# A change to a kernel

A Trainium2 kernel in Tile. Each change is traced through the code before it is run; then its result is given, and at the end why.

## The inputs

From the reference program:

~~~python
D_MODEL = 1024
BATCH = 1
SEQ = 512
DEPTH = 1
SSM_HEADS = 16
SSM_HEAD_DIM = 64
SSM_WIDTH = SSM_HEADS * SSM_HEAD_DIM
SSM_GROUPS = 2
SSM_STATE = 128
SSM_CONV = 4
SSM_CHUNK = 256
SSM_CONV_WIDTH = SSM_WIDTH + 2 * SSM_GROUPS * SSM_STATE
MLA_HEADS = 8
MLA_Q_RANK = 384
MLA_KV_RANK = 256
MLA_NOPE_DIM = 128
MLA_ROPE_DIM = 64
MLA_V_DIM = 128
MLA_WIDTH = MLA_HEADS * MLA_V_DIM
MIX_WIDTH = SSM_WIDTH + MLA_WIDTH
ATTN_BLOCK = 128
ROPE_THETA = 10000.0
IN_SPLITS = (SSM_WIDTH, SSM_CONV_WIDTH, SSM_HEADS, MLA_Q_RANK, MLA_KV_RANK, MLA_ROPE_DIM)
IN_WIDTH = sum(IN_SPLITS)
PEER_HEADS = 8
PEER_N_KEYS = 128
PEER_N_EXPERTS = PEER_N_KEYS ** 2
PEER_HALF_DIM = 128
PEER_TOPK = 16
PEER_TOKEN_BLOCK = 128
DEEPNORM_ALPHA = (2.0 * DEPTH) ** 0.25
DEEPNORM_BETA = (8.0 * DEPTH) ** -0.25
NORM_EPS = 1e-5
kernel_name = 'hybrid_ssd_mla_peer_block'
~~~

The reference program's inputs, by name, type and shape:

~~~text
x: float32 [1, 512, 1024]
ln_in_g: float32 [1024]
ln_in_b: float32 [1024]
w_in: float32 [1, 1024, 3280]
conv_w: float32 [1, 4, 1536]
conv_b: float32 [1, 1536]
dt_bias: float32 [1, 16]
a_log: float32 [1, 16]
d_skip: float32 [1, 16]
ssm_norm_g: float32 [1, 1024]
q_norm_g: float32 [1, 384]
w_q_b: float32 [1, 384, 1536]
kv_norm_g: float32 [1, 256]
w_kv_b: float32 [1, 256, 2048]
w_out: float32 [1, 2048, 1024]
ln_mix_g: float32 [1, 1024]
ln_mix_b: float32 [1, 1024]
w_query: float32 [1, 1024, 2048]
sub_keys: float32 [1, 8, 2, 128, 128]
u_table: float32 [1, 16384, 1024]
v_table: float32 [1, 16384, 1024]
ln_ffn_g: float32 [1, 1024]
ln_ffn_b: float32 [1, 1024]
~~~

## The kernel

This version passes the check below. Parts that the changes do not touch are left out, as marked.

~~~python
import math
from contextlib import ExitStack
import numpy as np
import concourse.bass as bass
import concourse.tile as tile
from concourse import mybir
from concourse._compat import with_exitstack
F32 = mybir.dt.float32
F32R = mybir.dt.float32r
F16 = mybir.dt.float16
BF16 = mybir.dt.bfloat16
I32 = mybir.dt.int32
U32 = mybir.dt.uint32
AF = mybir.ActivationFunctionType
OP = mybir.AluOpType
AX = mybir.AxisListType
PSUM = bass.MemoryType.PSUM
DRAM = bass.MemoryType.DRAM
S = 512
D = 1024
NB = 4
EPS = 1e-5
ALPHA = 2.0 ** 0.25
NEG = -1.0e30
SCALE = 192.0 ** -0.5
NT = 384
LEAD = 29
GSC = 2.0 ** 14
C_TRI, C_PQ, C_DK, C_RK = [i * 128 for i in range(4)]
C_COS = 512
C_SIN = C_COS + 512
C_END = C_SIN + 512
S_NT, S_NU, S_IO, S_IA, S_END = 0, 128, 256, 384, 640
P_CW, P_CB, P_LG, P_LB, P_QG, P_KG, P_SG, P_END = 0, 48, 60, 68, 76, 79, 81, 89
DBG = {}
@with_exitstack
def tile_block(ctx: ExitStack, tc: tile.TileContext, I, out):
    nc = tc.nc
    ctx.enter_context(tc.manual_schedule())
    V, A, T, G = nc.vector, nc.scalar, nc.tensor, nc.gpsimd
    opened = []
    def dump(name, ap):
        if name in DBG:
            nc.sync.dma_start(DBG[name], ap)
    def pool(name, bufs=1, **kw):
        p = tc.alloc_tile_pool(name=name, bufs=bufs, **kw)
        opened.append(p)
        return p
    def close(*ps):
        for p in ps:
            opened.remove(p)
            p.release()
    def mm3(ps, lh, ll, rh, rl, start, stop):
        T.matmul(ps, lh, rh, start=start, stop=False)
        T.matmul(ps, lh, rl, start=False, stop=False)
        T.matmul(ps, ll, rh, start=False, stop=stop)
    class Stream:
        def __init__(self, p, name, srcs, shape, raw=2, la=1, lo=None):
            self.lo = lo or (lambda n: V)
            self.p, self.name, self.srcs, self.shape, self.rawb, self.la = p, name, srcs, shape, raw, la
            self.raw, self.w, self.nl, self.ns = {}, {}, 0, 0
        def loads(self, m):
            while self.nl < min(m, len(self.srcs)):
                t = self.p.tile(self.shape, F32, name=self.name + "r", bufs=self.rawb)[:, :self.srcs[self.nl].shape[-1]]
                nc.sync.dma_start(t, self.srcs[self.nl])
                self.raw[self.nl] = t
                self.nl += 1
        def splits(self, m):
            while self.ns < min(m, len(self.srcs)):
# ... lines 70 to 73 left out
                h = self.p.tile(self.shape, F32R, name=self.name + "h", bufs=self.la + 1)[:, :w]
                l = self.p.tile(self.shape, F32R, name=self.name + "l", bufs=self.la + 1)[:, :w]
# ... lines 76 to 80 left out
        def get(self, n):
            self.w.pop(n - 1, None)
            self.splits(n + 1 + self.la)
            return self.w[n]
    def rsqrt(p, v, shape, tag):
        a = p.tile(shape, F32, name=tag + "a", bufs=2)
        b = p.tile(shape, F32, name=tag + "b", bufs=2)
        y = p.tile(shape, F32, name=tag + "y", bufs=2)
        V.tensor_scalar(a.bitcast(U32), v.bitcast(U32), 1, None, op0=OP.logical_shift_right)
        V.tensor_scalar(y.bitcast(U32), a.bitcast(U32), -1.0, float(0x5F3759DF), op0=OP.mult, op1=OP.add)
        for _ in range(3):
            V.scalar_tensor_tensor(a, y, -0.5, y, op0=OP.mult, op1=OP.mult)
            V.tensor_tensor(b, a, v, op=OP.mult)
            V.scalar_tensor_tensor(y, b, 1.5, y, op0=OP.add, op1=OP.mult)
        return y
    def norm_stats(p, t, tag):
        st = p.tile([128, 2, 6], F32, name=tag + "st", bufs=2)
        mv = p.tile([128, 2], F32, name=tag + "mv", bufs=2)
        ve = p.tile([128, 1], F32, name=tag + "ve", bufs=2)
        for i in range(2):
            V.bn_stats(st[:, i], t[:, i * 512:(i + 1) * 512])
        V.bn_aggr(mv, st.rearrange("p a b -> p (a b)"))
        V.tensor_scalar(ve, mv[:, 1:2], EPS, None, op0=OP.add)
        return mv, rsqrt(p, ve, [128, 1], tag)
    cst = pool("cst")
    cs2 = pool("cs2", side="right")
    C = cs2.tile([128, C_END], F32, name="C")
    PAR = cs2.tile([128, P_END], F32, name="PAR")
    HR = cs2.tile([128, 48], F32, name="HR")
    ident = cst.tile([128, 128], F32, name="ident")
    iotaE = cst.tile([128, 128, 8], F16, name="iotaE")
    iaE = cst.tile([128, 16, 16], F16, name="iaE")
# ... lines 113 to 115 left out
    idb = cs2.tile([128, 128], BF16, name="idb")
    nt4 = cs2.tile([128, 4, 128], BF16, name="nt4")
    nub = cs2.tile([128, 128], BF16, name="nub")
    ones = cs2.tile([128, 128], F32, name="ones")
    def rows(t, i):
        nc.sync.dma_start(t, bass.AP(tensor=I["rows"].tensor, offset=I["rows"].offset + i * D,
                                       ap=[[0, 128], [D, 2], [1, D]]))
    dram = pool("dram", space=DRAM)
    xsp = dram.tile([NB, 128, D], F32, name="xsp")
    gsp = dram.tile([NT // 64, 128, 128, 64], F32, name="gsp")
    wst = pool("wst")
    hp = pool("hp")
    HH = hp.tile([128, 8, S], F32R, name="HH")
    HL = hp.tile([128, 8, S], F32R, name="HL")
    xres = pool("xres")
    XH = xres.tile([128, NB, D], F32, name="XH")
    lat = pool("lat", side="right")
# ... lines 133 to 136 left out
    pa = lambda: psA.tile([128, 512], F32, name="pa")
    pb = lambda: psB.tile([128, 512], F32, name="pb")
    zt = ssd.tile([128, NB, D], F32, name="zt")
    lnp = pool("lnp")
    items, lo_eng = [], []
    def plan(srcs, eng=None):
        items.extend(srcs)
        lo_eng.extend([eng or V] * len(srcs))
    wo_ = [I["wo"][k] for k in range(16)]
    wqn_ = [I["wqn"][k * 128:(k + 1) * 128, e * 1024:(e + 1) * 1024] for e in range(2) for k in range(8)]
    ut_ = [I["ut"][i] for i in range(128)]
    plan([I["wf"][i] for i in range(13)] + [I["wz"][i] for i in range(8)] + [I["wf"][i] for i in range(13, 18)])
    plan([I["wqkv"][p][:, o:o + n] for p in range(4) for o, n in ((0, 896), (896, 640), (1536, 640))])
    plan(wo_)
    plan(wo_[:4])
    plan(wqn_, G)
    plan(wo_[4:], G)
    plan(wo_)
    plan([I["wqr"][m] for m in range(16)], G)
    plan(ut_[:LEAD], G)
    plan(wqn_, G)
    plan(ut_[LEAD:])
    win = Stream(wst, "wi", items, [128, 1024], raw=2, lo=lambda n: lo_eng[n])
    cnt = [0]
    def item():
        cnt[0] += 1
        return win.get(cnt[0] - 1)
    for b in range(NB):
        nc.sync.dma_start(XH[:, b], I["x"][b * 128:(b + 1) * 128, :])
# ... lines 166 to 169 left out
    C0 = lnp.tile([128, S_END], F32, name="C0")
# ... lines 171 to 175 left out
    mv4 = lnp.tile([128, NB, 2], F32, name="mv4")
    ve4 = lnp.tile([128, NB], F32, name="ve4")
    for b in range(NB):
        st6 = lnp.tile([128, 2, 6], F32, name="st6", bufs=2)
# ... lines 180 to 184 left out
    nm4 = lnp.tile([128, NB], F32, name="nm4")
# ... lines 186 to 192 left out
    for k in range(8):
        ps = pa() if k % 2 else pb()
        for b in range(NB):
            T.transpose(ps[:, b * 128:(b + 1) * 128], XH[:, b, k * 128:(k + 1) * 128], ident)
        ht = lnp.tile([128, S], F32, name="ht", bufs=2)
        A.activation(ht, ps, AF.Identity, bias=PAR[:, P_LB + k:P_LB + k + 1], scale=PAR[:, P_LG + k:P_LG + k + 1])
# ... lines 199 to 205 left out
    for b in range(NB):
        G.tensor_tensor(XH[:, b], XH[:, b], zt[:, 0], op=OP.mult)
        G.tensor_tensor(XH[:, b], XH[:, b], zt[:, 1], op=OP.add)
        G.dma_start(xsp[b], XH[:, b])
    close(lnp)
    xs = ssd.tile([128, NB, D], F32, name="xs")
    btok = ssd.tile([128, NB, 2, 128], F32, name="btok")
    bcT = ssd.tile([128, 4, S], F32, name="bcT")
    kd = lat.tile([128, S], F32, name="kd")
    qlh = lat.tile([128, 3, S], F32R, name="qlh")
    qll = lat.tile([128, 3, S], F32R, name="qll")
    kvh = lat.tile([128, 2, S], F32R, name="kvh")
    kvl = lat.tile([128, 2, S], F32R, name="kvl")
    kpe = [lat.tile([128, S], F32R, name=f"kpe{i}") for i in range(4)]
    wk = pool("wk")
    def proj(i):
        h, l = item()
        h = h.rearrange("p (k c) -> p k c", k=8)
        l = l.rearrange("p (k c) -> p k c", k=8)
        ps = pa()
        for k in range(8):
            mm3(ps, h[:, k], l[:, k], HH[:, k], HL[:, k], k == 0, k == 7)
        return ps
    cu, co = {}, {}
    def conv_a(i, ps):
        c = i - 1
        u = wk.tile([128, S + 3], F32, name="cu", bufs=2)
        a = wk.tile([128, S], F32, name="ca", bufs=3)
        V.memset(u[:, 0:3], 0.0)
        A.activation(u[:, 3:], ps, AF.Copy)
        w = lambda t: PAR[:, P_CW + c * 4 + t:P_CW + c * 4 + t + 1]
        V.tensor_scalar(a, u[:, 0:S], w(0), PAR[:, P_CB + c:P_CB + c + 1], op0=OP.mult, op1=OP.add)
        for t in range(1, 4):
            V.scalar_tensor_tensor(a, u[:, t:t + S], w(t), a, op0=OP.mult, op1=OP.add)
        cu[i] = a
    def conv_b(i):
        a = cu.pop(i)
        if i <= 4:
            o = bcT[:, i - 1]
        else:
            o = wk.tile([128, S], F32, name="co", bufs=2)
        A.activation(o, a, AF.Silu)
        co[i] = o
    def conv_c(i):
        o = co.pop(i)
        if i in (3, 4):
            return
        ps = pb()
        for c in range(NB):
            T.transpose(ps[:, c * 128:(c + 1) * 128], o[:, c * 128:(c + 1) * 128], ident)
        pv = ps.rearrange("p (c t) -> p c t", c=NB)
        if i <= 2:
            A.activation(btok[:, :, i - 1, :], pv, AF.Copy)
        else:
            A.activation(xs[:, :, (i - 5) * 128:(i - 4) * 128], pv, AF.Copy)
    dtt = ssw.tile([128, NB, 16], F32, name="dtt")
    nac = ssw.tile([128, NB, 16], F32, name="nac")
    eac = ssw.tile([128, NB, 16], F32, name="eac")
    dec_s = ssw.tile([128, NB, 16], F32, name="decs")
    cdec = ssw.tile([128, NB, 16], F32, name="cdec")
    aa = ssw.tile([128, NB, 16], F32, name="aa")
    ssq = ssw.tile([128, NB], F32, name="ssq")
    def dt_prep():
        ps = pb()
        for c in range(NB):
            T.transpose(ps[:, c * 16:(c + 1) * 16], kd[64:80, c * 128:(c + 1) * 128], ident[64:80, 64:80])
        t = [ssw.tile([128, NB, 16], F32, name=f"dp{i}") for i in range(5)]
        nA = ssw.tile([128, 16], F32, name="nA")
# ... lines 274 to 280 left out
        V.tensor_scalar(d, e, 2.0, None, op0=OP.add)
        V.reciprocal(r, d)
        V.tensor_tensor(e, e, r, op=OP.mult)
        V.tensor_tensor(d, e, e, op=OP.mult)
# ... lines 285 to 288 left out
        V.scalar_tensor_tensor(r, r, 2.0, e, op0=OP.mult, op1=OP.mult)
        V.scalar_tensor_tensor(dtt, x, 0.0, r, op0=OP.max, op1=OP.add)
# ... lines 291 to 293 left out
        ps = pb()
# ... lines 295 to 300 left out
        A.activation(f(eac), f(nac), AF.Exp, scale=-1.0)
# ... lines 302 to 308 left out
    def ssd_a(c, g):
        sl = slice(c * 128, (c + 1) * 128)
        if g == 0:
# ... lines 312 to 314 left out
            cbT = SD["cb"] = ssw.tile([128, 2, 128], F32, name="cbT")
            A.activation(cbT.rearrange("p a b -> p (a b)"), pc[:, :256], AF.Copy)
            SD["de"] = ssw.tile([128, 16, 128], F32, name="de")
# ... lines 318 to 330 left out
    def ssd_x(c):
        xdt = SD["xdt"] = ssw.tile([128, D], F32, name="xdt")
        V.tensor_tensor(hb(xdt), hb(xs[:, c]), dtt[:, c, :, None].to_broadcast([128, 16, 64]), op=OP.mult)
        if c < NB - 1:
            xdw = SD["xdw"] = ssw.tile([128, D], F32, name="xdw")
            V.tensor_tensor(hb(xdw), hb(xdt), dec_s[:, c, :, None].to_broadcast([128, 16, 64]), op=OP.mult)
        V.tensor_tensor(hb(xs[:, c]), hb(xs[:, c]), HR[:, 32:48, None].to_broadcast([128, 16, 64]), op=OP.mult)
    def ssd_off(c):
        y = xs[:, c]
        if c:
            for g in range(2):
                po = pb()
                T.matmul(po, bcT[:, 2 + g, c * 128:(c + 1) * 128], prev[0][:, g * 512:(g + 1) * 512],
                         start=True, stop=True)
                yo = ssw.tile([128, 512], F32, name="yo", bufs=2)
                V.tensor_tensor(hb(yo), hb(po), eac[:, c, g * 8:(g + 1) * 8, None].to_broadcast([128, 8, 64]), op=OP.mult)
                V.tensor_tensor(y[:, g * 512:(g + 1) * 512], y[:, g * 512:(g + 1) * 512], yo, op=OP.add)
    def ssd_y(c, g):
        y = xs[:, c]
        for q in (2 * g, 2 * g + 1):
            pd = pb()
            for h in range(4):
                hh = q * 4 + h
                T.matmul(pd[:, h * 128:(h + 1) * 128], SD["de"][:, hh],
                         SD["xdt"][:, (hh // 2) * 128:(hh // 2 + 1) * 128], start=True, stop=True)
            pv = bass.AP(tensor=pd.tensor, offset=pd.offset, ap=[pd.ap[0], [256, 2], [192, 2], [1, 64]])
            yv = y[:, q * 256:(q + 1) * 256].rearrange("p (a b q) -> p a b q", a=2, b=2)
            V.tensor_tensor(yv, yv, pv, op=OP.add)
    def ssd_s(c):
        nxt = ssw.tile([128, D], F32, name="prev", bufs=2)
        if c:
            V.tensor_tensor(hb(nxt), hb(prev[0]), cdec[:, c, :, None].to_broadcast([128, 16, 64]), op=OP.mult)
        for g in range(2):
            pS = pb()
            T.matmul(pS, btok[:, c, g], SD["xdw"][:, g * 512:(g + 1) * 512], start=True, stop=True)
            if c:
                V.tensor_tensor(nxt[:, g * 512:(g + 1) * 512], nxt[:, g * 512:(g + 1) * 512], pS, op=OP.add)
            else:
                A.activation(nxt[:, g * 512:(g + 1) * 512], pS, AF.Copy)
        prev[0] = nxt
    def gate(c):
        y = xs[:, c]
        V.tensor_tensor(y, y, zt[:, c], op=OP.mult)
        sc = ssw.tile([128, D], F32, name="xdw")
        A.activation(sc, y, AF.Square, accum_out=ssq[:, c:c + 1])
    def gate2(cs):
        n = len(cs)
        v = ssw.tile([128, n], F32, name=f"gv{n}", bufs=2)
        V.tensor_scalar(v, ssq[:, cs[0]:cs[0] + n], 1.0 / 1024, EPS, op0=OP.mult, op1=OP.add)
        rs = rsqrt(ssw, v, [128, n], f"rq{n}")
        for i, c in enumerate(cs):
            if i % 2:
                A.activation(xs[:, c], xs[:, c], AF.Copy, scale=rs[:, i:i + 1])
            else:
                V.tensor_scalar(xs[:, c], xs[:, c], rs[:, i:i + 1], None, op0=OP.mult)
    def rope(pool_, px, prot, tag):
        a = pool_.tile([128, S], F32, name=tag, bufs=2)
        b = pool_.tile([128, S], F32, name=tag, bufs=2)
        V.tensor_tensor(a, px, cosT, op=OP.mult)
        V.tensor_tensor(b, prot, sinT, op=OP.mult)
        V.tensor_tensor(a, a, b, op=OP.add)
        return a
    def k_rope():
        p1, p2 = pb(), pb()
        T.matmul(p1, C[0:64, C_DK:C_DK + 128], kd[0:64], start=True, stop=True)
        T.matmul(p2, C[0:64, C_RK:C_RK + 128], kd[0:64], start=True, stop=True)
        kr = rope(wk, p1, p2, "co")
        for e in range(2):
            a, z = slice(e * 64, e * 64 + 64), slice(64 - e * 64, 128 - e * 64)
            h, l = kpe[2 * e], kpe[2 * e + 1]
            V.memset(h[z].bitcast(F32), 0.0)
            V.memset(l[z].bitcast(F32), 0.0)
            A.activation(h[a], kr[a], AF.Copy)
            V.tensor_tensor(l[a], kr[a], h[a], op=OP.subtract)
    dp = dt_prep()
    for i in range(13):
        ps = proj(i)
# ... lines 408 to 431 left out
    def do(n):
        for f, *a in work[n]:
            f(*a)
# ... lines 435 to 454 left out
    def lat_sum(i):
        if i in (13, 16):
            pss[0] = pa()
        T.matmul(pss[0], ones, sqs.pop(i), start=i in (13, 16), stop=i in (15, 17))
    def lat_norm(i):
        n = 384 if i == 15 else 256
        r = wk2.tile([128, S], F32, name="rr")
        ve = wk2.tile([128, S], F32, name="sq", bufs=3)
        t2 = wk2.tile([128, S], F32, name="sq", bufs=3)
# ... lines 464 to 467 left out
        V.tensor_tensor(t2, t2, ve, op=OP.mult)
        V.scalar_tensor_tensor(r, t2, 1.5, r, op0=OP.add, op1=OP.mult)
        lo, hi, g0, oh, ol = (0, 3, P_QG, qlh, qll) if i == 15 else (3, 5, P_KG, kvh, kvl)
# ... lines 471 to 475 left out
    for i in range(13, 18):
        ps = proj(i)
        q = qraw[i - 13] = wk2.tile([128, S], F32, name=f"qr{i - 13}")
        A.activation(q, ps, AF.Copy)
        sqs[i] = wk2.tile([128, S], F32, name="sq", bufs=3)
# ... lines 481 to 490 left out
    mix = pool("mix")
    MH = mix.tile([128, 16, S], F32R, name="MH")
    ML = mix.tile([128, 16, S], F32R, name="ML")
    for k in range(8):
        ps = pa()
# ... lines 496 to 509 left out
    pp = lambda: psP.tile([128, 512], F32, name="pp")
    pt3 = [[ml.tile([128, 256], F32R, name=f"pt3{i}{j}") for j in range(2)] for i in range(2)]
# ... lines 512 to 515 left out
    def evac(ps, h, l):
        A.activation(h, ps, AF.Copy)
        V.tensor_tensor(l, ps, h, op=OP.subtract)
    def pair(nm, w=S, bufs=2):
        return (ml.tile([128, w], F32R, name=nm + "h", bufs=bufs), ml.tile([128, w], F32R, name=nm + "l", bufs=bufs))
    def mla_proj(h):
        p = h // 2
        if h % 2 == 0:
# ... lines 524 to 528 left out
            qx = ml.tile([128, S], F32, name="qx")
# ... lines 530 to 532 left out
            vh = ml.tile([128, NB, 256], F32R, name="vh", bufs=2)
            vl = ml.tile([128, NB, 256], F32R, name="vl", bufs=2)
# ... lines 535 to 554 left out
        ps = pp()
# ... lines 556 to 561 left out
        ps = pp()
# ... lines 563 to 568 left out
    def scores(h, qb):
# ... lines 570 to 572 left out
        ps = psS.tile([128, 512], F32, name="psc")
# ... lines 574 to 578 left out
        mx = ml.tile([128, 1], F32, name="mx", bufs=4)
        sm = ml.tile([128, 1], F32, name="sm", bufs=4)
        V.tensor_reduce(mx, ps[:, :n], axis=AX.X, op=OP.max)
        V.tensor_scalar(mx, mx, -SCALE, None, op0=OP.mult)
        P = ml.tile([128, S], F32, name="P", bufs=8)
# ... lines 584 to 587 left out
    TT = {}
    def p_tr(h, kb):
        ps = psT.tile([128, 512], F32, name="pt")
# ... lines 591 to 601 left out
    def p_v(h, kb):
        vh, vl = vv[h // 2]
        hs = slice((h % 2) * 128, (h % 2) * 128 + 128)
        if kb == 0:
            MO[h] = psO.tile([128, 512], F32, name="po")
        th, tl, q0 = TT.pop((h, kb))
        mm3(MO[h][:, q0:], vh[:, kb, hs], vl[:, kb, hs], th, tl, kb == 0, kb == 3)
        if kb == 3:
            evac(MO.pop(h), MH[:, 8 + h], ML[:, 8 + h])
    for _ in mla_proj(0):
# ... lines 612 to 622 left out
        for _ in g:
# ... lines 624 to 638 left out
    px = lambda: psX.tile([128, 512], F32, name="px")
    pw = lambda: psW.tile([128, 512], F32, name="pw")
    pu = lambda: psU.tile([128, 512], F32, name="pu")
    xt = pool("xt", side="right")
    XTH = xt.tile([128, 8, NT], F32R, name="XTH")
    XTL = xt.tile([128, 8, NT], F32R, name="XTL")
    rt = pool("rt", side="right")
    X3H = rt.tile([128, 8, 128], F32R, name="X3H")
    X3L = rt.tile([128, 8, 128], F32R, name="X3L")
    lnq = pool("lnq")
    ROW = lnq.tile([128, 2, D], F32, name="ROW")
    rows(ROW, 2)
    hres = {}
    def load_h(b):
        hres[b] = lnq.tile([128, D], F32, name="hres", bufs=2)
        nc.sync.dma_start(hres[b], xsp[b])
    def w_out_step(acc, bl, k):
        h, l = item()
        for b in bl:
            bs = slice(b * 128, (b + 1) * 128)
            for e in range(2):
                cs = slice(e * 512, (e + 1) * 512)
                mm3(acc[b, e], MH[:, k, bs], ML[:, k, bs], h[:, cs], l[:, cs], k == 0, k == 15)
    def ln_mix(b, acc):
        t = lnq.tile([128, D], F32, name="xm", bufs=2)
        for e in range(2):
            cs = slice(e * 512, (e + 1) * 512)
            V.scalar_tensor_tensor(t[:, cs], hres[b][:, cs], ALPHA, acc[b, e], op0=OP.mult, op1=OP.add)
        mv, rs = norm_stats(lnq, t, "lm")
        V.scalar_tensor_tensor(t, t, mv[:, 0:1], ROW[:, 0], op0=OP.subtract, op1=OP.mult)
        V.scalar_tensor_tensor(t, t, rs, ROW[:, 1], op0=OP.mult, op1=OP.add)
        nc.sync.dma_start(xsp[b], t)
        return t
    def xt_block(b, t):
        bs = slice(b * 128, (b + 1) * 128)
        for e in range(2):
            ps = px()
            for k in range(4):
                T.transpose(ps[:, k * 128:(k + 1) * 128], t[:, (e * 4 + k) * 128:(e * 4 + k + 1) * 128], ident)
            pv_ = ps.rearrange("p (k c) -> p k c", k=4)
            oh, ol = (X3H[:, e * 4:e * 4 + 4], X3L[:, e * 4:e * 4 + 4]) if b == 3 else \
                (XTH[:, e * 4:e * 4 + 4, bs], XTL[:, e * 4:e * 4 + 4, bs])
            A.activation(oh, pv_, AF.Copy)
            V.tensor_tensor(ol, pv_, oh, op=OP.subtract)
    SK = rt.tile([128, 16, 128], F32, name="SK")
    nc.sync.dma_start(SK.rearrange("p a b -> p (a b)"), I["skT"])
    sc, scb, qT = {}, {}, {}
    def w_query_fm(m):
        if m < 16:
            h, l = item()
            h = h.rearrange("p (k c) -> p k c", k=8)
            l = l.rearrange("p (k c) -> p k c", k=8)
            ps = pw()
            for k in range(8):
                mm3(ps[:, :256], h[:, k], l[:, k], XTH[:, k, 128:384], XTL[:, k, 128:384], k == 0, k == 7)
            qT[m] = rt.tile([128, 256], F32, name="qT", bufs=2)
            A.activation(qT[m], ps[:, :256], AF.Copy)
        if m > 0:
            m -= 1
            q = qT.pop(m)
            for e in range(2):
                b = 1 + e
                if m == 0:
                    sc[b] = rt.tile([128, 16, 128], F32, name="sc", bufs=2)
                if m % 4 == 0:
                    scb[b] = px()
                T.matmul(scb[b][:, (m % 4) * 128:(m % 4 + 1) * 128], q[:, e * 128:(e + 1) * 128], SK[:, m],
                         start=True, stop=True)
                if m % 4 == 3:
                    A.activation(sc[b][:, m - 3:m + 1].rearrange("p a b -> p (a b)"), scb[b], AF.Copy)
    def w_query_tm(b, pool_q):
        xh = (lambda k: (X3H[:, k], X3L[:, k])) if b == 3 else \
            (lambda k: (XTH[:, k, b * 128:(b + 1) * 128], XTL[:, k, b * 128:(b + 1) * 128]))
        sc[b] = rt.tile([128, 16, 128], F32, name="sc", bufs=2)
        pend = []
        def finish(hf, q):
            for e in range(2):
                ps = px()
                for k in range(4):
                    T.transpose(ps[:, k * 128:(k + 1) * 128], q[:, (e * 4 + k) * 128:(e * 4 + k + 1) * 128], ident)
                qt = rt.tile([128, 512], F32, name="qt", bufs=2)
                A.activation(qt, ps, AF.Copy)
                yield 0
                ps = px()
                m0 = hf * 8 + e * 4
                for k in range(4):
                    T.matmul(ps[:, k * 128:(k + 1) * 128], qt[:, k * 128:(k + 1) * 128], SK[:, m0 + k],
                             start=True, stop=True)
                A.activation(sc[b][:, m0:m0 + 4].rearrange("p a b -> p (a b)"), ps, AF.Copy)
                yield 0
        tail = iter(())
        for hf in range(2):
            acc = [pool_q(), pool_q()]
            for k in range(8):
                h, l = item()
                xh_, xl_ = xh(k)
                for e in range(2):
                    cs = slice(e * 512, (e + 1) * 512)
                    mm3(acc[e], xh_, xl_, h[:, cs], l[:, cs], k == 0, k == 7)
                if k % 2:
                    next(tail, None)
                yield 1.3
            q = rt.tile([128, D], F32, name="eq")
            for e in range(2):
                A.activation(q[:, e * 512:(e + 1) * 512], acc[e], AF.Copy)
            tail = finish(hf, q)
        for _ in tail:
            yield 0.3
    TV, TI, TS, PO = {}, {}, {}, {}
    def top16(src, w, val, idx, n):
        for g0 in range(0, n, 4):
            gs = range(g0, min(n, g0 + 4))
            t2 = {}
            for g in gs:
                V.max(val[:, g, 0:8], src(g))
            for g in gs:
                V.max_index(idx[:, g, 0:8], val[:, g, 0:8], src(g))
            for g in gs:
                t2[g] = rt.tile([128, 128], F32, name="t2", bufs=4)[:, :w]
                V.match_replace(t2[g], val[:, g, 0:8], src(g), NEG)
            for g in gs:
                V.max(val[:, g, 8:16], t2[g])
            for g in gs:
                V.max_index(idx[:, g, 8:16], val[:, g, 8:16], t2[g])
            yield len(gs) * 5 * (0.065 + w * 0.00105)
    def stage1(b):
        TV[b] = rt.tile([128, 16, 16], F32, name="tv", bufs=3)
        TI[b] = rt.tile([128, 16, 16], U32, name="ti", bufs=3)
        yield from top16(lambda g: sc[b][:, g], 128, TV[b], TI[b], 16)
        sc.pop(b)
    IJG = {}
    def stage2(b):
        tv = TV[b].rearrange("p (h e) a -> p h e a", e=2)
        cand = rt.tile([128, 8, 88], F32, name="cand")
        for c0, a0, na, w in ((0, 0, 1, 16), (16, 1, 3, 8), (40, 4, 12, 4)):
            sh = [128, 8, na, w]
            V.tensor_tensor(cand[:, :, c0:c0 + na * w].rearrange("p h (a b) -> p h a b", a=na),
                            tv[:, :, 0, a0:a0 + na, None].to_broadcast(sh),
                            tv[:, :, 1, None, 0:w].to_broadcast(sh), op=OP.add)
        yield 1.0
        ts = rt.tile([128, 8, 16], F32, name="ts", bufs=2)
        po = rt.tile([128, 8, 16], U32, name="po", bufs=2)
        yield from top16(lambda g: cand[:, g], 88, ts, po, 8)
        sm_ = lambda n, dt=F32: rt.tile([128, 128], dt, name=n)
        p3, p2, pf, a1, af, b1 = sm_("p3", U32), sm_("p2", U32), sm_("pf"), sm_("a1"), sm_("af"), sm_("b1")
        abf = rt.tile([128, 2, 128], F16, name="abf")
        pos = po.rearrange("p h k -> p (h k)")
        V.tensor_scalar(p3, pos, 3, None, op0=OP.logical_shift_right)
        V.tensor_scalar(p2, pos, 2, None, op0=OP.logical_shift_right)
        V.tensor_copy(pf, pos)
        V.tensor_scalar(a1, p3, -1.0, 0.0, op0=OP.add, op1=OP.max)
        V.scalar_tensor_tensor(af, p2, -6.0, a1, op0=OP.add, op1=OP.max)
        V.tensor_scalar(a1, af, 8.0, 8.0, op0=OP.mult, op1=OP.add)
        V.tensor_scalar(b1, af, 4.0, 24.0, op0=OP.mult, op1=OP.add)
        V.tensor_copy(abf[:, 0], af)
        V.tensor_tensor(a1, a1, b1, op=OP.min)
        V.tensor_scalar(b1, af, 0.0, 8.0, op0=OP.is_equal, op1=OP.mult)
        V.tensor_tensor(pf, pf, a1, op=OP.subtract)
        V.tensor_tensor(abf[:, 1], pf, b1, op=OP.add)
        ti = rt.tile([128, 2, 8, 16], F16, name="tif")
        V.tensor_copy(ti.rearrange("p e h a -> p h e a"), TI[b].rearrange("p (h e) a -> p h e a", e=2))
        yield 1.8
        ijg = rt.tile([128, 3, 8, 16], F32, name="ijg", bufs=2)
        eq = rt.tile([128, 16, 16, 16], F16, name="eq")
        sh = [128, 16, 16, 16]
        abv = abf.rearrange("p e (h k) -> p (e h) k", k=16)
        V.tensor_tensor(eq, abv[:, :, None, :].to_broadcast(sh), iaE[:, None].to_broadcast(sh), op=OP.is_equal)
        V.tensor_tensor(eq, eq, ti.rearrange("p e h a -> p (e h) a")[:, :, :, None].to_broadcast(sh), op=OP.mult)
        yield 6.6
        for w in (8, 4, 2):
            V.tensor_tensor(eq[:, :, :w], eq[:, :, :w], eq[:, :, w:2 * w], op=OP.add)
        V.tensor_tensor(ijg[:, 0:2].rearrange("p e h k -> p (e h) k"), eq[:, :, 0], eq[:, :, 1], op=OP.add)
        d = rt.tile([128, 8, 16], F32, name="dd")
        sm = rt.tile([128, 8], F32, name="smm")
        V.tensor_tensor(d, ts, ts[:, :, 0:1].to_broadcast([128, 8, 16]), op=OP.subtract)
        A.activation(d, d, AF.Exp)
        yield 2.7
        V.tensor_reduce(sm, d, axis=AX.X, op=OP.add)
        V.reciprocal(sm, sm)
        V.tensor_tensor(ijg[:, 2], d, sm[:, :, None].to_broadcast([128, 8, 16]), op=OP.mult)
        IJG[b] = ijg
        yield 0.6
    def build_g(b):
        ijg = IJG.pop(b)
        ps = pw()
        for e in range(3):
            T.transpose(ps[:, e * 128:(e + 1) * 128], ijg[:, e].rearrange("p h k -> p (h k)"), ident)
        ijT = gb.tile([128, 2, 128], F16, name="ijT", bufs=2)
        gT = gb.tile([128, 2, 128], F16, name="gT", bufs=2)
        A.activation(ijT.rearrange("p a b -> p (a b)"), ps[:, 0:256], AF.Copy)
        A.activation(gT[:, 0], ps[:, 256:384], AF.Copy, scale=GSC)
        V.scalar_tensor_tensor(gT[:, 1], ps[:, 256:384], GSC, gT[:, 0], op0=OP.mult, op1=OP.subtract)
        yield 0.4
        bc = [128, 128, 8]
        for g in range(16):
            t0 = g * 8
            if g % 8 == 0:
                stg = gb.tile([128, 128, 64], F32, name="stg")
            oj = gb.tile(bc, F16, name="oj", bufs=2)
            oi = gb.tile(bc, F16, name="oi", bufs=2)
            g1 = gb.tile(bc, F16, name="g1", bufs=2)
            V.tensor_tensor(oj, iotaE, ijT[:, 1, None, t0:t0 + 8].to_broadcast(bc), op=OP.is_equal)
            V.tensor_tensor(oi, iotaE, ijT[:, 0, None, t0:t0 + 8].to_broadcast(bc), op=OP.is_equal)
            V.tensor_tensor(g1, oi, gT[:, 1, None, t0:t0 + 8].to_broadcast(bc), op=OP.mult)
            V.tensor_tensor(oi, oi, gT[:, 0, None, t0:t0 + 8].to_broadcast(bc), op=OP.mult)
            yield 2.5
            for hf in range(2):
                ps = pw()
                for t in range(4):
                    tt = hf * 4 + t
                    T.matmul(ps[:, t * 128:(t + 1) * 128], oj[:, :, tt], oi[:, :, tt], start=True, stop=False)
                    T.matmul(ps[:, t * 128:(t + 1) * 128], oj[:, :, tt], g1[:, :, tt], start=False, stop=True)
                q0 = (t0 + hf * 4) % 64
                A.activation(stg[:, :, q0:q0 + 4].rearrange("p i t -> p t i"),
                             ps.rearrange("p (t i) -> p t i", t=4), AF.Copy, scale=1.0 / GSC)
            if g % 8 == 7:
                for q in range(4):
                    nc.sync.dma_start(gsp[b * 2 + g // 8][:, q * 32:(q + 1) * 32], stg[:, q * 32:(q + 1) * 32])
        yield 0.1
    acc0, acc1 = {}, {}
    def pump(g, us):
        if g is None:
            return False
        while us > 0:
            c = next(g, None)
            if c is None:
                return False
            us -= c
        return True
    def chain(*gs):
        for g in gs:
            yield from g
    load_h(0)
    load_h(1)
    acc = {(0, e): pu() for e in range(2)}
    for k in range(16):
        w_out_step(acc, (0,), k)
    x0 = ln_mix(0, acc)
    load_h(2)
    acc = {(b, e): pw() for b in (1, 2) for e in range(2)}
    for k in range(4):
        w_out_step(acc, (1, 2), k)
    xt_block(0, x0)
    for _ in w_query_tm(0, pu):
        pass
    fill = stage1(0)
    for k in range(4, 16):
        w_out_step(acc, (1, 2), k)
        pump(fill, 1.6)
    pump(fill, 1e9)
    x1 = ln_mix(1, acc)
    load_h(3)
    x2 = ln_mix(2, acc)
    fill = stage2(0)
    acc = {(3, e): pu() for e in range(2)}
    for k in range(16):
        w_out_step(acc, (3,), k)
        if k == 6:
            xt_block(1, x1)
        if k == 10:
            xt_block(2, x2)
    x3_ = ln_mix(3, acc)
    for m in range(5):
        w_query_fm(m)
        pump(fill, 2.0)
    xt_block(3, x3_)
    close(lnq)
    close(mix)
    ap_ = pool("act")
    gb = pool("gb")
    fill = chain(fill, build_g(0))
    for m in range(5, 17):
        w_query_fm(m)
        pump(fill, 2.6)
    ACT = {}
    def u_chunk(c):
        h, l = item()
        h = h.rearrange("p (k j) -> p k j", k=8)
        l = l.rearrange("p (k j) -> p k j", k=8)
        ps = pu()[:, :NT]
        for k in range(8):
            mm3(ps, h[:, k], l[:, k], XTH[:, k], XTL[:, k], k == 0, k == 7)
        ACT[c] = ap_.tile([128, NT], F32, name="act", bufs=LEAD)
        A.activation(ACT[c], ps, AF.Gelu)
    fill = chain(fill, stage1(1), stage1(2), stage2(1), build_g(1), stage2(2), build_g(2))
    more = True
    for uc in range(LEAD):
        more = pump(fill, 3.9)
        u_chunk(uc)
    uc = LEAD
    while more:
        more = pump(fill, 5.0)
    for _ in w_query_tm(3, pu):
        pass
    close(gb)
    close(psW)
    close(psX)
    psV = pool("psV", space=PSUM)
    va = [[psV.tile([128, 512], F32, name=f"va{b}{e}") for e in range(2)] for b in range(3)]
# ... lines 938 to 940 left out
    def load_g(q):
        if q < 32 and q not in gt:
            gt[q] = vst.tile([128, NT // 64, 4, 64], F32, name="gt", bufs=2)
            nc.sync.dma_start(gt[q], gsp[:, :, q * 4:(q + 1) * 4, :].rearrange("b j i t -> j b i t"))
    PP = {}
    def v_prep(c):
        load_g(c // 4)
        if c % 4 == 0:
            load_g(c // 4 + 1)
        a = ACT.pop(c)
        P = vst.tile([128, NT], F32, name="P", bufs=2)
        Ph = vst.tile([128, NT], F32R, name="Ph", bufs=2)
        Pl = vst.tile([128, NT], F32R, name="Pl", bufs=2)
        V.tensor_tensor(P.rearrange("p (b t) -> p b t", t=64), a.rearrange("p (b t) -> p b t", t=64),
                        gt[c // 4][:, :, c % 4, :], op=OP.mult)
        A.activation(Ph, P, AF.Copy)
        V.tensor_tensor(Pl, P, Ph, op=OP.subtract)
        PP[c] = (Ph, Pl)
        if c % 4 == 3:
            gt.pop(c // 4)
    def v_chunk(c):
        h, l = vs.get(c)
        if c + 1 < 128 and c + 1 in ACT:
            v_prep(c + 1)
        Ph, Pl = PP.pop(c)
        for b in range(3):
            bs = slice(b * 128, (b + 1) * 128)
            for e in range(2):
                cs = slice(e * 512, (e + 1) * 512)
                T.matmul(va[b][e], Ph[:, bs], h[:, cs], start=c == 0, stop=False)
                T.matmul(va[b][e], Ph[:, bs], l[:, cs], start=False, stop=False)
            for e in range(2):
                cs = slice(e * 512, (e + 1) * 512)
                T.matmul(va[b][e], Pl[:, bs], h[:, cs], start=False, stop=c == 127)
    X3 = {}
    def gather():
        yield from stage1(3)
        yield from stage2(3)
        ijg = IJG.pop(3)
        ix = gp_.tile([128, 128], I32, name="ix")
        f = lambda z: z.rearrange("p h k -> p (h k)")
        V.scalar_tensor_tensor(ix, f(ijg[:, 0]), 128.0, f(ijg[:, 1]), op0=OP.mult, op1=OP.add)
        g3 = gp_.tile([128, 128], F32, name="g3")
        V.tensor_copy(g3, f(ijg[:, 2]))
        yield 0.5
        close(rt)
        gp2 = X3["pool"] = pool("gp2", side="right")
        x3 = gp2.tile([128, D], F32, name="x3")
        nc.sync.dma_start(x3, xsp[3])
        hd = gp2.tile([128, 128], F32, name="hd")
        ac = [gp2.tile([128, D], F32, name=f"ac{i}") for i in range(2)]
        V.memset(ac[0], 0.0)
        V.memset(ac[1], 0.0)
        R = {}
        def fetch(s):
            if s < 256:
                R[s] = gp2.tile([128, D], F32, name="row", bufs=3)
                G.indirect_dma_start(out=R[s], out_offset=None, in_=I["u"] if s < 128 else I["v"],
                                     in_offset=bass.IndirectOffsetOnAxis(ap=ix[:, s % 128:s % 128 + 1], axis=0))
        fetch(0)
        fetch(1)
        for s in range(256):
            fetch(s + 2)
            r = R.pop(s)
            if s < 128:
                V.scalar_tensor_tensor(r, r, 1.0, x3, op0=OP.mult, op1=OP.mult, accum_out=hd[:, s:s + 1])
                if s == 127:
                    A.activation(hd, hd, AF.Gelu)
                    yield 0.2
                    V.tensor_tensor(hd, hd, g3, op=OP.mult)
            else:
                V.scalar_tensor_tensor(ac[s % 2], r, hd[:, s - 128:s - 127], ac[s % 2], op0=OP.mult, op1=OP.add)
            yield 1.2
        V.tensor_tensor(ac[0], ac[0], ac[1], op=OP.add)
        V.scalar_tensor_tensor(ac[0], x3, ALPHA, ac[0], op0=OP.mult, op1=OP.add)
        X3["t"] = ac[0]
        yield 2.3
    gp_ = pool("gp")
    fill = gather()
    vc = 0
    v_prep(0)
    while vc < 128:
        if uc < 128:
            u_chunk(uc)
            uc += 1
            pump(fill, 1.4)
        v_chunk(vc)
        vc += 1
        pump(fill, 2.0)
    pump(fill, 1e9)
    close(gp_)
    close(vst)
    close(ap_)
    fin = pool("fin")
    R2 = fin.tile([128, 2, D], F32, name="R2")
    rows(R2, 4)
    xr = {}
    for b in range(3):
        xr[b] = fin.tile([128, D], F32, name=f"xr{b}")
# ... lines 1040 to 1055 left out
def _host(inp):
# ... lines 1057 to 1092 left out
    c[:, C_COS:C_COS + 512] = np.tile(np.cos(ang).T.astype(f), (4, 1))
    c[:, C_SIN:C_SIN + 512] = np.tile(np.concatenate([-np.sin(ang).T, np.sin(ang).T]).astype(f), (2, 1))
# ... lines 1095 to 1115 left out
def kernel(**inputs):
    import concourse.bacc as bacc
    from concourse.bass_utils import run_bass_kernel_spmd
    arrays = _host(inputs)
    nc = bacc.Bacc("TRN2", target_bir_lowering=False, num_devices=1)
    ins = {k: nc.dram_tensor(k, v.shape, mybir.dt.from_np(v.dtype), kind="ExternalInput").ap() for k, v in arrays.items()}
    out = nc.dram_tensor("out_0_dram", (S, D), F32, kind="ExternalOutput").ap()
    with tile.TileContext(nc) as tc:
        tile_block(tc, ins, out)
    r = run_bass_kernel_spmd(nc, [arrays], core_ids=[0])
    return r.results[0]["out_0_dram"].reshape(1, S, D)
~~~

## The check

Each version is built for the chip and then run in the instruction-level simulator with its race detector on. The run must end, and the outputs must be finite and agree with the reference within bounds. A version can fail by a data race, a semaphore race, a deadlock, NaN or inf, wrong values, a read of memory that it has not written, or a refusal by the build. The simulator fills memory that was never written with NaN and refuses most reads of bytes that still belong to an earlier tile. Tile gives a tile its slot at its first write; tiles of one tag take their slots in the order in which the code first writes them, while other ready work may be reordered; a deadlock over slots is found when the kernel is built.

## Change 1, to the kernel above

~~~diff
--- before.py
+++ after.py
@@ -24,7 +24,8 @@
 NEG = -1.0e30
 SCALE = 192.0 ** -0.5
 NT = 384
-LEAD = 29
+LEAD = 38
+UPOOL = 34
 GSC = 2.0 ** 14
 C_TRI, C_PQ, C_DK, C_RK = [i * 128 for i in range(4)]
 C_COS = 512
@@ -148,15 +149,12 @@
     plan([I["wf"][i] for i in range(13)] + [I["wz"][i] for i in range(8)] + [I["wf"][i] for i in range(13, 18)])
     plan([I["wqkv"][p][:, o:o + n] for p in range(4) for o, n in ((0, 896), (896, 640), (1536, 640))])
     plan(wo_)
-    plan(wo_[:4])
-    plan(wqn_, G)
-    plan(wo_[4:], G)
     plan(wo_)
     plan([I["wqr"][m] for m in range(16)], G)
-    plan(ut_[:LEAD], G)
-    plan(wqn_, G)
-    plan(ut_[LEAD:])
-    win = Stream(wst, "wi", items, [128, 1024], raw=2, lo=lambda n: lo_eng[n])
+    plan(wqn_)
+    plan(ut_[:UPOOL], G)
+    plan(ut_[UPOOL:])
+    win = Stream(wst, "wi", items, [128, 1024], raw=3, lo=lambda n: lo_eng[n])
     cnt = [0]
     def item():
         cnt[0] += 1
@@ -211,13 +209,13 @@
     xs = ssd.tile([128, NB, D], F32, name="xs")
     btok = ssd.tile([128, NB, 2, 128], F32, name="btok")
     bcT = ssd.tile([128, 4, S], F32, name="bcT")
-    kd = lat.tile([128, S], F32, name="kd")
     qlh = lat.tile([128, 3, S], F32R, name="qlh")
     qll = lat.tile([128, 3, S], F32R, name="qll")
     kvh = lat.tile([128, 2, S], F32R, name="kvh")
     kvl = lat.tile([128, 2, S], F32R, name="kvl")
     kpe = [lat.tile([128, S], F32R, name=f"kpe{i}") for i in range(4)]
     wk = pool("wk")
+    kd = wk.tile([128, S], F32, name="kd")
     def proj(i):
         h, l = item()
         h = h.rearrange("p (k c) -> p k c", k=8)
@@ -643,14 +641,12 @@
     XTH = xt.tile([128, 8, NT], F32R, name="XTH")
     XTL = xt.tile([128, 8, NT], F32R, name="XTL")
     rt = pool("rt", side="right")
-    X3H = rt.tile([128, 8, 128], F32R, name="X3H")
-    X3L = rt.tile([128, 8, 128], F32R, name="X3L")
-    lnq = pool("lnq")
+    lnq = pool("lnq", side="right")
     ROW = lnq.tile([128, 2, D], F32, name="ROW")
     rows(ROW, 2)
     hres = {}
     def load_h(b):
-        hres[b] = lnq.tile([128, D], F32, name="hres", bufs=2)
+        hres[b] = lnq.tile([128, D], F32, name="hres", bufs=3)
         nc.sync.dma_start(hres[b], xsp[b])
     def w_out_step(acc, bl, k):
         h, l = item()
@@ -660,7 +656,7 @@
                 cs = slice(e * 512, (e + 1) * 512)
                 mm3(acc[b, e], MH[:, k, bs], ML[:, k, bs], h[:, cs], l[:, cs], k == 0, k == 15)
     def ln_mix(b, acc):
-        t = lnq.tile([128, D], F32, name="xm", bufs=2)
+        t = lnq.tile([128, D], F32, name="xm", bufs=3)
         for e in range(2):
             cs = slice(e * 512, (e + 1) * 512)
             V.scalar_tensor_tensor(t[:, cs], hres[b][:, cs], ALPHA, acc[b, e], op0=OP.mult, op1=OP.add)
@@ -680,8 +676,6 @@
                 (XTH[:, e * 4:e * 4 + 4, bs], XTL[:, e * 4:e * 4 + 4, bs])
             A.activation(oh, pv_, AF.Copy)
             V.tensor_tensor(ol, pv_, oh, op=OP.subtract)
-    SK = rt.tile([128, 16, 128], F32, name="SK")
-    nc.sync.dma_start(SK.rearrange("p a b -> p (a b)"), I["skT"])
     sc, scb, qT = {}, {}, {}
     def w_query_fm(m):
         if m < 16:
@@ -690,33 +684,32 @@
             l = l.rearrange("p (k c) -> p k c", k=8)
             ps = pw()
             for k in range(8):
-                mm3(ps[:, :256], h[:, k], l[:, k], XTH[:, k, 128:384], XTL[:, k, 128:384], k == 0, k == 7)
-            qT[m] = rt.tile([128, 256], F32, name="qT", bufs=2)
-            A.activation(qT[m], ps[:, :256], AF.Copy)
+                mm3(ps[:, :NT], h[:, k], l[:, k], XTH[:, k], XTL[:, k], k == 0, k == 7)
+            qT[m] = rq.tile([128, NT], F32, name="qT", bufs=2)
+            A.activation(qT[m], ps[:, :NT], AF.Copy)
         if m > 0:
             m -= 1
             q = qT.pop(m)
-            for e in range(2):
-                b = 1 + e
-                if m == 0:
-                    sc[b] = rt.tile([128, 16, 128], F32, name="sc", bufs=2)
+            for b in range(3):
                 if m % 4 == 0:
-                    scb[b] = px()
-                T.matmul(scb[b][:, (m % 4) * 128:(m % 4 + 1) * 128], q[:, e * 128:(e + 1) * 128], SK[:, m],
+                    scb[b] = pu() if b == 2 else px()
+                T.matmul(scb[b][:, (m % 4) * 128:(m % 4 + 1) * 128], q[:, b * 128:(b + 1) * 128], SK[:, m],
                          start=True, stop=True)
                 if m % 4 == 3:
-                    A.activation(sc[b][:, m - 3:m + 1].rearrange("p a b -> p (a b)"), scb[b], AF.Copy)
+                    t = rq.tile([128, 4, 128], F32, name="sc", bufs=6)
+                    A.activation(t.rearrange("p a b -> p (a b)"), scb[b], AF.Copy)
+                    for i in range(4):
+                        sc[b, m - 3 + i] = t[:, i]
     def w_query_tm(b, pool_q):
-        xh = (lambda k: (X3H[:, k], X3L[:, k])) if b == 3 else \
-            (lambda k: (XTH[:, k, b * 128:(b + 1) * 128], XTL[:, k, b * 128:(b + 1) * 128]))
-        sc[b] = rt.tile([128, 16, 128], F32, name="sc", bufs=2)
-        pend = []
+        s3 = rt.tile([128, 16, 128], F32, name="s3")
+        for i in range(16):
+            sc[b, i] = s3[:, i]
         def finish(hf, q):
             for e in range(2):
                 ps = px()
                 for k in range(4):
                     T.transpose(ps[:, k * 128:(k + 1) * 128], q[:, (e * 4 + k) * 128:(e * 4 + k + 1) * 128], ident)
-                qt = rt.tile([128, 512], F32, name="qt", bufs=2)
+                qt = rq.tile([128, 512], F32, name="qt", bufs=2)
                 A.activation(qt, ps, AF.Copy)
                 yield 0
                 ps = px()
@@ -724,14 +717,14 @@
                 for k in range(4):
                     T.matmul(ps[:, k * 128:(k + 1) * 128], qt[:, k * 128:(k + 1) * 128], SK[:, m0 + k],
                              start=True, stop=True)
-                A.activation(sc[b][:, m0:m0 + 4].rearrange("p a b -> p (a b)"), ps, AF.Copy)
+                A.activation(s3[:, m0:m0 + 4].rearrange("p a b -> p (a b)"), ps, AF.Copy)
                 yield 0
         tail = iter(())
         for hf in range(2):
             acc = [pool_q(), pool_q()]
             for k in range(8):
                 h, l = item()
-                xh_, xl_ = xh(k)
+                xh_, xl_ = X3H[:, k], X3L[:, k]
                 for e in range(2):
                     cs = slice(e * 512, (e + 1) * 512)
                     mm3(acc[e], xh_, xl_, h[:, cs], l[:, cs], k == 0, k == 7)
@@ -745,40 +738,38 @@
         for _ in tail:
             yield 0.3
     TV, TI, TS, PO = {}, {}, {}, {}
-    def top16(src, w, val, idx, n):
-        for g0 in range(0, n, 4):
-            gs = range(g0, min(n, g0 + 4))
-            t2 = {}
-            for g in gs:
-                V.max(val[:, g, 0:8], src(g))
-            for g in gs:
-                V.max_index(idx[:, g, 0:8], val[:, g, 0:8], src(g))
-            for g in gs:
-                t2[g] = rt.tile([128, 128], F32, name="t2", bufs=4)[:, :w]
-                V.match_replace(t2[g], val[:, g, 0:8], src(g), NEG)
-            for g in gs:
-                V.max(val[:, g, 8:16], t2[g])
-            for g in gs:
-                V.max_index(idx[:, g, 8:16], val[:, g, 8:16], t2[g])
-            yield len(gs) * 5 * (0.065 + w * 0.00105)
-    def stage1(b):
-        TV[b] = rt.tile([128, 16, 16], F32, name="tv", bufs=3)
-        TI[b] = rt.tile([128, 16, 16], U32, name="ti", bufs=3)
-        yield from top16(lambda g: sc[b][:, g], 128, TV[b], TI[b], 16)
-        sc.pop(b)
+    def top16(src, w, val, idx, gs):
+        t2 = {}
+        for g in gs:
+            V.max(val[:, g, 0:8], src(g))
+        for g in gs:
+            V.max_index(idx[:, g, 0:8], val[:, g, 0:8], src(g))
+        for g in gs:
+            t2[g] = rt.tile([128, 128], F32, name="t2", bufs=4)[:, :w]
+            V.match_replace(t2[g], val[:, g, 0:8], src(g), NEG)
+        for g in gs:
+            V.max(val[:, g, 8:16], t2[g])
+        for g in gs:
+            V.max_index(idx[:, g, 8:16], val[:, g, 8:16], t2[g])
+        return len(gs) * 5 * (0.065 + w * 0.00105)
     IJG = {}
-    def stage2(b):
-        tv = TV[b].rearrange("p (h e) a -> p h e a", e=2)
-        cand = rt.tile([128, 8, 88], F32, name="cand")
+    def stage1(b, q):
+        if q == 0:
+            TV[b] = rt.tile([128, 16, 16], F32, name="tv", bufs=4)
+            TI[b] = rt.tile([128, 16, 16], U32, name="ti", bufs=4)
+            TS[b] = rt.tile([128, 8, 16], F32, name="ts", bufs=4)
+            PO[b] = rt.tile([128, 8, 16], U32, name="po", bufs=4)
+        yield top16(lambda g: sc[b, g], 128, TV[b], TI[b], range(4 * q, 4 * q + 4))
+        tv = TV[b].rearrange("p (h e) a -> p h e a", e=2)[:, 2 * q:2 * q + 2]
+        cand = rt.tile([128, 2, 88], F32, name="cand", bufs=3)
         for c0, a0, na, w in ((0, 0, 1, 16), (16, 1, 3, 8), (40, 4, 12, 4)):
-            sh = [128, 8, na, w]
+            sh = [128, 2, na, w]
             V.tensor_tensor(cand[:, :, c0:c0 + na * w].rearrange("p h (a b) -> p h a b", a=na),
                             tv[:, :, 0, a0:a0 + na, None].to_broadcast(sh),
                             tv[:, :, 1, None, 0:w].to_broadcast(sh), op=OP.add)
-        yield 1.0
-        ts = rt.tile([128, 8, 16], F32, name="ts", bufs=2)
-        po = rt.tile([128, 8, 16], U32, name="po", bufs=2)
-        yield from top16(lambda g: cand[:, g], 88, ts, po, 8)
+        yield 0.4 + top16(lambda g: cand[:, g - 2 * q], 88, TS[b], PO[b], range(2 * q, 2 * q + 2))
+    def stage2(b):
+        ts, po = TS[b], PO[b]
         sm_ = lambda n, dt=F32: rt.tile([128, 128], dt, name=n)
         p3, p2, pf, a1, af, b1 = sm_("p3", U32), sm_("p2", U32), sm_("pf"), sm_("a1"), sm_("af"), sm_("b1")
         abf = rt.tile([128, 2, 128], F16, name="abf")
@@ -798,7 +789,7 @@
         ti = rt.tile([128, 2, 8, 16], F16, name="tif")
         V.tensor_copy(ti.rearrange("p e h a -> p h e a"), TI[b].rearrange("p (h e) a -> p h e a", e=2))
         yield 1.8
-        ijg = rt.tile([128, 3, 8, 16], F32, name="ijg", bufs=2)
+        ijg = rt.tile([128, 3, 8, 16], F32, name="ijg", bufs=3)
         eq = rt.tile([128, 16, 16, 16], F16, name="eq")
         sh = [128, 16, 16, 16]
         abv = abf.rearrange("p e (h k) -> p (e h) k", k=16)
@@ -868,48 +859,46 @@
     def chain(*gs):
         for g in gs:
             yield from g
-    load_h(0)
-    load_h(1)
-    acc = {(0, e): pu() for e in range(2)}
+    def chain(*gs):
+        for g in gs:
+            yield from g
+    for b in range(3):
+        load_h(b)
+    acc = {(b, e): pu() if b == 0 else pw() for b in range(3) for e in range(2)}
     for k in range(16):
-        w_out_step(acc, (0,), k)
-    x0 = ln_mix(0, acc)
-    load_h(2)
-    acc = {(b, e): pw() for b in (1, 2) for e in range(2)}
-    for k in range(4):
-        w_out_step(acc, (1, 2), k)
-    xt_block(0, x0)
-    for _ in w_query_tm(0, pu):
-        pass
-    fill = stage1(0)
-    for k in range(4, 16):
-        w_out_step(acc, (1, 2), k)
-        pump(fill, 1.6)
-    pump(fill, 1e9)
-    x1 = ln_mix(1, acc)
-    load_h(3)
-    x2 = ln_mix(2, acc)
-    fill = stage2(0)
+        w_out_step(acc, (0, 1, 2), k)
+    xm = {}
+    for b in range(3):
+        xm[b] = ln_mix(b, acc)
+        if b == 0:
+            load_h(3)
     acc = {(3, e): pu() for e in range(2)}
     for k in range(16):
         w_out_step(acc, (3,), k)
-        if k == 6:
-            xt_block(1, x1)
-        if k == 10:
-            xt_block(2, x2)
-    x3_ = ln_mix(3, acc)
-    for m in range(5):
+        if k in (7, 10, 13):
+            xt_block(k // 3 - 2, xm[k // 3 - 2])
+    close(mix)
+    rq = pool("rq")
+    X3H = rq.tile([128, 8, 128], F32R, name="X3H")
+    X3L = rq.tile([128, 8, 128], F32R, name="X3L")
+    SK = rq.tile([128, 16, 128], F32, name="SK")
+    nc.sync.dma_start(SK.rearrange("p a b -> p (a b)"), I["skT"])
+    xm[3] = ln_mix(3, acc)
+    fill = iter(())
+    for m in range(17):
         w_query_fm(m)
-        pump(fill, 2.0)
-    xt_block(3, x3_)
-    close(lnq)
-    close(mix)
+        if m == 4:
+            xt_block(3, xm[3])
+            close(lnq)
+        if m % 4 == 0 and m:
+            fill = chain(fill, *[stage1(b, m // 4 - 1) for b in range(3)])
+        pump(fill, 3.9)
+    fill = chain(fill, stage2(0), stage2(1), stage2(2))
+    for _ in w_query_tm(3, pu):
+        pump(fill, 1.4)
+    close(rq)
     ap_ = pool("act")
     gb = pool("gb")
-    fill = chain(fill, build_g(0))
-    for m in range(5, 17):
-        w_query_fm(m)
-        pump(fill, 2.6)
     ACT = {}
     def u_chunk(c):
         h, l = item()
@@ -920,16 +909,15 @@
             mm3(ps, h[:, k], l[:, k], XTH[:, k], XTL[:, k], k == 0, k == 7)
         ACT[c] = ap_.tile([128, NT], F32, name="act", bufs=LEAD)
         A.activation(ACT[c], ps, AF.Gelu)
-    fill = chain(fill, stage1(1), stage1(2), stage2(1), build_g(1), stage2(2), build_g(2))
+    fill = chain(fill, build_g(0), build_g(1), build_g(2))
     more = True
-    for uc in range(LEAD):
+    uc = 0
+    while uc < LEAD and more:
         more = pump(fill, 3.9)
         u_chunk(uc)
-    uc = LEAD
+        uc += 1
     while more:
         more = pump(fill, 5.0)
-    for _ in w_query_tm(3, pu):
-        pass
     close(gb)
     close(psW)
     close(psX)
@@ -972,9 +960,10 @@
             for e in range(2):
                 cs = slice(e * 512, (e + 1) * 512)
                 T.matmul(va[b][e], Pl[:, bs], h[:, cs], start=False, stop=c == 127)
-    X3 = {}
+    X3, GS = {}, [-1, 0]
     def gather():
-        yield from stage1(3)
+        for q in range(4):
+            yield from stage1(3, q)
         yield from stage2(3)
         ijg = IJG.pop(3)
         ix = gp_.tile([128, 128], I32, name="ix")
@@ -1000,6 +989,9 @@
         fetch(0)
         fetch(1)
         for s in range(256):
+            GS[0] = s
+            if s == 0:
+                yield 0.1
             fetch(s + 2)
             r = R.pop(s)
             if s < 128:
@@ -1019,14 +1011,24 @@
     fill = gather()
     vc = 0
     v_prep(0)
+    more = True
     while vc < 128:
+        w = 1.0
         if uc < 128:
             u_chunk(uc)
             uc += 1
-            pump(fill, 1.4)
+            w = 2.0
         v_chunk(vc)
         vc += 1
-        pump(fill, 2.0)
+        if GS[0] < 0:
+            more = pump(fill, 1.7 * w)
+        else:
+            left = (128 - uc) * 2 + (128 - vc - (128 - uc))
+            want = 256 - max(0.0, 256 * (left - 8) / GS[1])
+            while more and GS[0] < want:
+                more = pump(fill, 0.1)
+        if GS[0] >= 0 and GS[1] == 0:
+            GS[1] = (128 - uc) * 2 + (128 - vc - (128 - uc)) - 8
     pump(fill, 1e9)
     close(gp_)
     close(vst)
~~~

### Trace

1. The diff, hunk by hunk.
 - Constants: `LEAD` 29 to 38, new `UPOOL = 34`.
 - Plan: `wo_` is streamed once for blocks 0-2 and once for block 3; one `plan(wqn_)` goes, and the one left defaults to V. `raw=3`.
 - `kd` moves from `lat` to `wk`.
 - `lnq` moves to the right side; X3H, X3L and SK leave `rt`; `hres` and `xm` get 3 buffers.
 - `w_query_fm` covers three blocks, with `sc` as [128,4,128] tiles, 6 buffers, in `rq`; `scb[2]` comes from `pu`.
 - `w_query_tm` gets `s3` in `rt` and `qt` in `rq`; its `q` still has `name="eq"` in `rt`.
 - `stage1` is cut into quarters that also do the second top-16; `ts`, `po`, `tv`, `ti` get 4 buffers, `cand` and `ijg` 3.
 - Driver: 17 `w_query_fm` calls with pumping, then `w_query_tm(3, pu)` pumped at 1.4, `close(rq)`, then `act` and `gb`.
 - `u_chunk` loop bound, and `GS` pacing in the final loop.

2. Does the item order match? Code order after the attention part: 16 `wo_` items in `w_out_step(acc, (0, 1, 2), k)`, 16 for block 3, 16 in `w_query_fm` (m < 16), 16 in `w_query_tm`, then `ut_`. The plan reads `plan(wo_)` twice, `wqr`, `wqn_`, `ut_[:UPOOL]`, `ut_[UPOOL:]`. The item counts agree.

3. Is `kd` still alive for its readers? `k_rope` reads `kd[0:64]` and itself takes `rope(wk, p1, p2, "co")`, so `wk` is open there. `dt_prep` is partly left out, as are the lines that write `kd`; only the pool changes, not the name. Nothing printed breaks this.

4. PSUM. The six accumulators are two `pu` and four `pw`, the numbers that the old code also held at once. The next `acc = {(3, e): pu() ...}` follows `ln_mix(0, acc)`, which reads the old pair. In `w_query_fm`, `scb[0]` and `scb[1]` hold `px` over four calls. `xt_block(3, ...)` takes `px` after call m == 4, in which column 3 was evacuated (`if m % 4 == 3`), and the next `scb` begins in call 5. No overlap.

5. Pools. `lnq` lies above `rt` on the right and closes at m == 4, before `close(rt)` in `gather`. On the left `close(mix)` comes before `rq`, and `close(rq)` before `act`. `xt_block` and `w_query_fm` name X3H, SK and `rq` as closure variables; X3H is evaluated only for `b == 3`, and all are bound before use. Total space cannot be formed from the printed lines.

6. Are `sc` tiles read before their slots return? Six slots, three tiles per quarter, so quarter 2 (call 12) takes quarter 0's slots. One `stage1` piece A costs 20*(0.065+128*0.00105) = 3.988, and piece B costs 0.4+10*(0.065+0.0924) = 1.974. With `pump(fill, 3.9)`: m=4 does A0; m=5 B0, A1; m=6 B1, A2; m=7 B2 and the generator ends. All `sc` reads of quarter 0 are in code by m=6, before call 12. The same pattern serves quarters 1 and 2; m=16 does A0 of quarter 3. Closed by these counts.

7. Does quarter 3 finish before `close(rq)`? `w_query_tm` yields 8 + 8 + 4 times, so there are 20 pumps of 1.4. Pump 1: B0; 2: A1; 3: B1; 4: A2; 5: B2. The last read of `sc` in `rq` is at pump 4. That closes, but the pumps that follow run `stage2` inside `w_query_tm`, which the old code never did: there both `w_query_tm` calls ran under `pass`.

8. What do those two share? `w_query_tm` has `q = rt.tile([128, D], F32, name="eq")`, and `stage2` has `eq = rt.tile([128, 16, 16, 16], F16, name="eq")`. Same pool and tag, with no `bufs` argument; `pool` defaults to `bufs=1`, so there is one slot. Can a new first write come between another tile's write and its last read?

9. By hand, hf = 0. Pump 6 (k=5): `stage2(0)` to `yield 1.8`. Pump 7 (k=6): `eq` is first written, to `yield 6.6`. Pump 8 (k=7): the adds and the `ijg` write that reads `eq[:, :, 0]` and `eq[:, :, 1]`, to `yield 2.7`. So the first `eq` has had its last read when the code then allocates `q` for hf = 0 and writes it by `A.activation(q[...], acc[e], AF.Copy)`. That turn is sound.

10. hf = 1. k=0, pump 9: `yield 0.6` leaves 0.8, so `stage2(1)` runs to `yield 1.8`. k=1: `if k % 2: next(tail, None)` emits the e=0 transposes of `q`. Pump 10: `stage2(1)` emits `V.tensor_tensor(eq, abv..., iaE..., op=OP.is_equal)`, the first write of a new `eq` tile. `finish` has two yields per e: k=3 gives the e=0 score matmuls, and only k=5 gives the e=1 transposes, which read `q[:, 512:1024]`. The new `eq` therefore needs a slot whose holder still has reads four k-steps later in the code.

11. Could the later reads still run while that write waits? The kernel enters `tc.manual_schedule()`; taken as keeping code order on each engine, V stands at the `eq` write. The low halves of the weights for the remaining `wqn_` items are V's: `plan(wqn_)` now has `eng or V`. `get(n)` calls `splits(n + 1 + la)` with la = 1, so at k=1 the items k=1 and k=2 are split; the split of k=3 is emitted at k=2, behind the `eq` write on V (body of `splits` partly left out; its engine is from `self.lo`).

12. TensorE then needs `l` of k=3 in `mm3(acc[e], xh_, xl_, h[:, cs], l[:, cs], ...)`, which stands before the e=1 transposes in code. With code order kept on TensorE too, the transposes at k=5 cannot overtake. The cycle: `eq` write waits for release of `q`; `q` waits for the k=5 transposes; those stand behind the k=3 matmul; that waits for a V split behind the `eq` write. Were the scheduler free to lift all later ready V work over the blocked write, the cycle would open, because the transposes need nothing that waits for that write.

13. Other `rt` tags. `ijg` has 3 buffers for blocks 0-2, and block 3 comes after `build_g(0)` in code. `tv`, `ti`, `ts`, `po` have one slot per block. `cand` and `t2` are read out inside the same piece. These close.

14. The final loop. `GS[1]` is set at the end of the trip in which `GS[0]` first becomes non-negative, before the `else` branch divides by it. With `uc` = 38, `u_chunk(38)` takes act slot 0, whose reader `v_prep(0)` is already emitted. `xm` and `hres` have 3 slots; `xm[3]` is written after `xt_block(0, xm[0])`, and `load_h(3)` follows `ln_mix(0)`. These close.

15. Weighing: the data flow holds in every place that could be followed, and the one fault met is the single `eq` slot shared by `q` and by the `stage2` now pumped inside `w_query_tm`. In code order it is a certain slot cycle at pump 10, found at build. The doubt lies in how far scheduling may reorder ready V work past the blocked write, and secondarily in the unformed space sum. The forecast is a deadlock over the slot of tag `eq`.

Verdict before the run: it deadlocks (chance of passing: 24 in 100).

### Result

The version deadlocked.

~~~text
DeadlockException: Deadlock detected!
Tile eq_5322 (needed by I-5323, InstTensorTensor from kernel.py::796) is waiting for a slot of tag 'eq' (without tag= or offset=, a tile's tag is its name) of pool 'rt' (bufs=1); all of that tag's slots are held by eq_5261.
Tile wir_5329 (needed by I-5330, InstDMACopy from kernel.py::66) is waiting for a slot of tag 'wir' (without tag= or offset=, a tile's tag is its name) of pool 'wst' (bufs=3); all of that tag's slots are held by wir_5245, wir_5270, wir_5306.
If the tiles on a line above must be live at the same time, raise bufs= for their tag or give some of them another tag.
  line 1125, in kernel: with tile.TileContext(nc) as tc:
~~~

## Trying a fix

Steps 8 to 12 found this: eq_5322 is the `eq` that `stage2(1)` writes, pool 'rt' has bufs=1, and its holder eq_5261 is `q` of hf = 0, still awaiting the k=5 transposes. The wir_5329 line follows from the stall. The repair tried takes `q` off the tag of `stage2`; `rq` closes only after `w_query_tm`.

~~~diff
--- before.py
+++ after.py
@@ -732,5 +732,5 @@
                     next(tail, None)
                 yield 1.3
-            q = rt.tile([128, D], F32, name="eq")
+            q = rq.tile([128, D], F32, name="qm")
             for e in range(2):
                 A.activation(q[:, e * 512:(e + 1) * 512], acc[e], AF.Copy)
~~~

With its own tag, `q` no longer blocks `eq`, and the hf = 0 tail makes its four steps at k = 1, 3, 5 and 7, before the hf = 1 `q` is written, so one slot is enough. `rq` grows by 4 KiB to about 39 KiB per partition, under the 64 KiB of `mix` that was closed before it. The remaining risk is a fault that the build had not reached. Chance of passing: 82 in 100.

The patched version passed the check.

The run confirms that no slot cycle and no other fault remain for the check; the patched version was not run on a chip. The patch cures the fault and keeps the pumping inside `w_query_tm`. It gives up no overlap, only 4 KiB per partition in `rq` for that pool's life. A tag of its own for `q` in `rt` would also break the cycle, at a cost in `rt`. That the raw-slot line follows from the stall rests on left-out lines of `splits`.

## Why change 1 failed

The message says that `eq_5322` waits for the one slot of its tag, which `eq_5261` holds. Tile releases a holder only after its last use, and here the transposes at k=5 that still read `q` come behind work that waits, through a V split, for the blocked `eq` write. The engine of that split rests on left-out lines of `splits`. Before the change both lines shared the tag too, but each `w_query_tm` ran to its end under `pass`, so no `stage2` step came between the first write of `q` and its last read.

On a chip. The build stops while the instructions are being ordered, so no program exists and nothing reaches a chip.

The trace in hindsight. The forecast was right. Steps 8 to 10 decided it, and they hold.

Step 14 is false in "With `uc` = 38". The loop ends when `more` turns false: each `build_g` takes eight pumps of 3.9, and the 25th pump yields 0.1 and ends, so `uc` is 25. `u_chunk(38)` then comes at `vc` = 13, after `v_prep(0)`, so its closing survives.

Steps 3, 5 and 11 lean on left-out lines, and step 12 on an assumed order. The message settles that no reordering escaped the cycle. It names the raw slots `wir`, a second wait that step 12 gives only as a split. The patched version passed, so the space sum that step 15 left open held there.

To carry over. When a generator is newly pumped inside another, list the tags both use in one pool and count the tiles of each tag that are live at once against its buffers. Where a tile needs a holder's slot, either the holder's last use is emitted before the new tile's first write, or that use must be able to run without anything that waits for that write.
